# A change to a kernel

A Trainium2 kernel in raw Bass. Each change is traced through the code before it is run; then its result is given, and at the end why.

## The inputs

From the reference program:

~~~python
D_MODEL = 1024
BATCH = 1
SEQ = 256
DEPTH = 1
GDN_HEADS = 8
GDN_HEAD_DIM = 128
GDN_WIDTH = GDN_HEADS * GDN_HEAD_DIM
SSD_HEADS = 16
SSD_HEAD_DIM = 64
SSD_WIDTH = SSD_HEADS * SSD_HEAD_DIM
SSD_GROUPS = 2
SSD_STATE = 128
BC_WIDTH = SSD_GROUPS * SSD_STATE
MIX_WIDTH = GDN_WIDTH + SSD_WIDTH
CONV_K = 7
CHUNK = 64
N_EXPERTS = 16
EXPERT_FF = 512
EC_FACTOR = 2
EPS = 1e-6
DT_MIN = 1e-3
DT_MAX = 0.1
CONV_CH = 3 * GDN_WIDTH + SSD_WIDTH + 2 * BC_WIDTH
GATE_CH = GDN_WIDTH + SSD_WIDTH
SCALAR_CH = 4 * GDN_HEADS + 2 * SSD_HEADS
PROJ_OUT = CONV_CH + GATE_CH + SCALAR_CH
F32 = jnp.float32
DEPTH_2 = 2
BLOCK = 128
NEG = -1e30
MLA_HEADS = 8
MLA_Q_RANK = 256
MLA_KV_RANK = 128
MLA_NOPE = 64
MLA_ROPE = 32
MLA_V = 64
MLA_WIDTH = MLA_HEADS * MLA_V
ROPE_THETA = 10000.0
SWA_HEADS = 8
SWA_KV_HEADS = 2
SWA_GROUP = SWA_HEADS // SWA_KV_HEADS
SWA_HEAD_DIM = 64
SWA_WINDOW = 128
SWA_WIDTH = SWA_HEADS * SWA_HEAD_DIM
SWA_KV_WIDTH = SWA_KV_HEADS * SWA_HEAD_DIM
N_BRANCH = 3
def setup_inputs(seed=0):
    out = dict(first_inputs(seed))
    for name, value in second_inputs(seed + 1).items():
        if name != "x":
            out[name + "_2"] = value
    return out
def setup_inputs(seed=0):
    import zlib
    import numpy as np
    out = dict(_drawn_inputs(seed))
    spreads = {}
    factors = {'conv_b': 3.408,
     'gdn_norm_w': 4.728,
     'ssd_D': 5.606,
     'ssd_norm_w': 3.967,
     'norm2_w': 3.921,
     'b_ada_2': 2.773,
     'g_q_2': 8.0,
     'g_kv_2': 3.103,
     'sink_2': 28.578,
     'lam_k1_2': 8.0,
     'lam_k2_2': 19.842,
     'lam_q2_2': 2.817,
     'g_sub_2': 3.165}
    for name, (base, spread) in spreads.items():
        noise = np.random.default_rng([zlib.crc32(name.encode()), seed]).standard_normal(out[name].shape)
        drawn = base * np.exp(spread * noise) if base else spread * noise
        out[name] = __import__('jax').numpy.asarray(drawn.astype(out[name].dtype))
    for name, factor in factors.items():
        out[name] = (out[name] * factor).astype(out[name].dtype)
    return out
~~~

## The kernel

This version passes the check below. Parts that the changes do not touch are left out, as marked.

~~~python
import math
from contextlib import ExitStack
import concourse.bass as bass
from concourse import mybir
import numpy as np
P = 128
F32 = mybir.dt.float32
F32R = mybir.dt.float32r
ALU = mybir.AluOpType
ACT = mybir.ActivationFunctionType
AX_X = mybir.AxisListType.X
EPS = 1e-6
T = 256
TT = T // P
D = 1024
DK = D // P
GH, GD = 8, 128
# ... lines 18 to 20 left out
CONV_CH = 3 * GH * GD + SH * SP_ + 2 * SG * P
CT = CONV_CH // P
GATE_CH = GH * GD + SH * SP_
# ... lines 24 to 30 left out
NE, CAP, FF = 16, 32, 512
# ... lines 32 to 46 left out
BLK = 4096
RING = 5
COLW = 512
HI = 2048
COPIES = 16
IN_BIAS, IN_GATES, IN_MIXED, IN_TOKENS = RING, RING + 1, RING + 2, RING + 3
FIRST_PLACES = (3, 2, IN_BIAS, IN_GATES, 1, 0, RING - 1, IN_MIXED, IN_TOKENS)
NEXT_PLACES = FIRST_PLACES[:-1]
# ... lines 55 to 64 left out
MODS = 3 * DK
# ... lines 66 to 69 left out
        self.sem, self.names, self.n = sem, names.split(), 0
    def at(self, name, r=0):
        return r * len(self.names) + self.names.index(name) + 1
    def one(self, name):
        due = self.names[self.n % len(self.names)]
        assert due == name, (due, name)
        self.n += 1
        return 1
# ... lines 78 to 86 left out
def constants_mixer():
# ... lines 88 to 90 left out
    parts = [eye, np.ones((P, P)), col >= row, col <= row,
# ... lines 92 to 119 left out
def stream_plan():
    plan = [("w_in", 0, 0, DK, n * COLW, COLW) for n in range((CONV_CH + GATE_CH) // COLW)]
# ... lines 122 to 146 left out
def hybrid_kernel(nc, A, out, scratch):
    plan = stream_plan()
    parts_of = [(n, i, -(-k * w // HI)) for n, (name, _, _, k, _, w) in enumerate(plan) if name in SPLIT
                for i in range(-(-k * w // HI))]
    n1, n2 = (next(n for n, block in enumerate(plan) if block[0] == name) for name in ("w_gate", "w_in_2"))
    slot = [n % 2 if n < n1 else FIRST_PLACES[n - n1] if n < n1 + len(FIRST_PLACES) else NEXT_PLACES[(n - n1 - len(FIRST_PLACES)) % len(NEXT_PLACES)]
            if n < n2 else LAYER_SLOTS[(n - n2) % (RING - 1)] for n in range(len(plan))]
    ctx = ExitStack()
    with ctx:
        def sem(name):
            return ctx.enter_context(nc.semaphore(name))
# ... lines 158 to 163 left out
        bank = [ctx.enter_context(nc.psum_tensor(f"bank{i}", [P, 512], F32)) for i in range(8)]
        ring, ring_r = zip(*[twin(f"ring{i}", BLK) for i in range(RING - 1)])
# ... lines 166 to 183 left out
        n2_rows = sb("n2_rows", DK)
# ... lines 185 to 259 left out
        with ExitStack() as st:
            xn2, xn2_r = twin("xn2", TT, D, where=st)
            with ExitStack() as s2:
                xn2_hi = s2.enter_context(nc.sbuf_tensor("xn2_hi", [P, TT, D], F32R))
# ... lines 264 to 272 left out
            sel = w_hi_r[0][:, 0:TT * NE * CAP].rearrange("p (t n) -> p t n", t=TT)
# ... lines 274 to 276 left out
            xsT = sb("xsT", DK, NE * CAP, where=st)
# ... lines 278 to 281 left out
            halves = {IN_MIXED: (place_half[:], w_hi[1][:]),
# ... lines 283 to 286 left out
            lam = picks.rearrange("p a (l n) -> p (a l n)", l=L2).rearrange("p (a l n) -> p a l n", a=4, l=L2)
            lsum = sb("lsum", 2, L2, where=st)
# ... lines 289 to 332 left out
        landed = [sem(f"landed{i}") for i in range(IN_TOKENS + 1)]
# ... lines 334 to 344 left out
        def parts(block):
            name, i, k0, nk, c0, n = block
            if isinstance(i, tuple):
                return [A[name][0, e].rearrange("(p k) n -> p (k n)", p=P)[:, k0 * n:(k0 + nk) * n] for e in i]
            return [A[name][i].rearrange("(k p) n -> p k n", p=P)[:, k0:k0 + nk, c0:c0 + n]]
# ... lines 350 to 358 left out
        for h, (n, i, m) in enumerate(parts_of):
            name, l, _, _, c0, w = plan[n]
# ... lines 361 to 369 left out
        def part_views(h):
            n, i, m = parts_of[h]
            nk, w = plan[n][3], plan[n][5]
# ... lines 373 to 378 left out
        front_act = Steps(sem("front_act"), "rms n0 n1 n2 n3 n4 n5 n6 n7 beta lnd eg ed")
        front_dve = Steps(sem("front_dve"), "cols xn0 xn1 g gc halves rows done")
# ... lines 381 to 397 left out
        NAT = [(vnat, VT0, t, q) for t in range(TT) for q in range(2)] \
# ... lines 399 to 406 left out
        gdn_pe = [Steps(sem(f"gdn_pe{s}"), "P5 X5 Y5 P6 Y6 u S K2 Q2 u2 o") for s in range(2)]
# ... lines 408 to 411 left out
        ssd_y_pe = Steps(sem("ssd_y_pe"), "y")
# ... lines 413 to 425 left out
        mix_gdn, mix_ssd = Steps(sem("mix_gdn"), "pair"), Steps(sem("mix_ssd"), "mixed")
        delta_norm, token_norm = sem("delta_norm"), sem("token_norm")
        mix_sums = Steps(sem("mix_sums"), "ssd")
        mixT_pe = Steps(sem("mixT_pe"), "bank")
# ... lines 430 to 434 left out
        n_out = next(n for n, block in enumerate(plan) if block[0] == "w_out")
        def wo_piece(q):
            n, at = n_out + q // 4, q % 4 * HI // 2
            return [v[slot[n]][:, at:at + HI // 2].rearrange("p (k n) -> p k n", k=2) for v in (ring, ring_r)] + [wo_home[q % 4]]
# ... lines 439 to 444 left out
        pre_act = Steps(sem("pre_act"), "lam")
        pre_dve = Steps(sem("pre_dve"), "table lam mod g0 g1 g2 g3 f0 f1")
        table_out = sem("table_out")
        rt_act = Steps(sem("rt_act"), "n0 n1 n2 squares exp hi0 hi1")
# ... lines 449 to 451 left out
        gat_pe = Steps(sem("gat_pe"), "k")
        gat_act = Steps(sem("gat_act"), "k")
        sw_pe = Steps(sem("sw_pe"), "bank")
        sw_dve = Steps(sem("sw_dve"), "bank")
# ... lines 456 to 462 left out
        ln_act = Steps(sem("ln_act"), "n0 n1 n2 n3")
# ... lines 464 to 485 left out
        def proj_jobs(b):
# ... lines 487 to 489 left out
            if b == 0:
                return [[("nat", 0, 512, t, [(cqkv[:, t, :], 0, 416, ACT.Copy, 1.0), (zb[:, t, 0:96], 416, 512, ACT.Silu, 1.0)]),
                         ("nat", 0, 416, t, [(zb[:, t, 96:512], 0, 416, ACT.Silu, 1.0)])] for t in range(TT)]
            if b == 1:
                return [[("T", i * 256, 256, None, [(flat(qbT[:, 2 * i:2 * i + 2, :]), 0, 512, ACT.Copy, DS ** -0.5)])
                         for i in range(2)],
                        [("T", 0, 128, None, [(kbT[:, 0, :], 0, 256, ACT.Copy, 1.0)]),
                         ("both", 0, 256, None, [(vb[:, t, :], 256 * t + 128, 256 * t + 256, ACT.Copy, 1.0) for t in range(TT)])],
                        [("nat", 0, 512, t, [(zb[:, t, :], 0, 512, ACT.Silu, 1.0)]) for t in range(TT)]]
            return [[("T", i * 256, 256, None, [(flat(dst[:, 2 * i:2 * i + 2, :]), 0, 512, ACT.Copy, s)]) for i in range(2)]
                    for dst, s in ((qcT, DD ** -0.5), (kcT, 1.0))] + \
                   [[("nat", 0, 512, t, [(vc[:, t, :], 0, 512, ACT.Copy, 1.0)]) for t in range(TT)]]
# ... lines 502 to 521 left out
            return cols[:, c:c + 1]
        block = ctx.enter_context(nc.Block())
        @block.sync
        def _(sp):
            sp.dma_start(xres[:], A["x"][0].rearrange("(t p) d -> p t d", p=P)).then_inc(load_x, 16)
            sp.dma_start(eye[:], A["tri"][:, 0, :]).then_inc(load_eye, 16)
            for i, (name, at, lo, n) in enumerate(ROW_LOADS):
                sp.dma_start(rows[at % P:at % P + n, at // P, :], A[name + "_rows"][lo:lo + n, :]).then_inc(load_rows, 16)
            sp.dma_start(wscal[:], A["w_in"][0].rearrange("(k p) n -> p k n", p=P)[:, :, PROJ - SCAL:PROJ]
                         ).then_inc(load_small, 16)
            for dst, name in ((brow, "dtb"), (arow, "alog"), (drow, "ssd_D")):
                lo = 0
                for part in (A[name] if isinstance(A[name], list) else [A[name]]):
# ... lines 535 to 549 stand in the diff
                    sp.wait_ge(table_out, 16)
                    for q in range(P // COPIES):
# ... lines 552 to 565 stand in the diff
                    for i in range(2):
                        sp.dma_start(w_r[:, :, i * NE:(i + 1) * NE], A["w_router"][0].rearrange("(k p) e -> p k e", p=P)
                                     ).then_inc(load_router, 16)
                    for src, at, n_rows in LATE_ROW_LOADS:
                        sp.dma_start(rows[at - V_GPOST:at - V_GPOST + n_rows, 4, :], src).then_inc(load_late_rows, 16)
                    sp.dma_start(slots[:], A["slots"]).then_inc(load_router, 16)
                    sp.dma_start(n2_rows[:], A["norm2_w"][0].rearrange("(p k) -> p k", p=P)).then_inc(load_router, 16)
            sp.wait_ge(cmb_dve.sem, cmb_dve.at("done1"))
            for i in range(4):
                t, half = i // 2, i % 2
                sp.wait_ge(x_done, i + 1)
                sp.dma_start(out[0, t * P:(t + 1) * P, half * COLW:(half + 1) * COLW], xres[:, t, half * COLW:(half + 1) * COLW]
                             ).then_inc(stored, 16)
            sp.wait_ge(stored, 4 * 16)
        @block.tensor
        def _(pe):
            taken = [0]
            def take(name):
                n = taken[0]
                taken[0] += 1
                got, i, _, nk, _, w = plan[n]
                assert got == name, (got, name)
                pe.wait_ge(landed[slot[n]], arrived(n))
                if not isinstance(i, tuple):
                    return ring[slot[n]][:, 0:nk * w].rearrange("p (k n) -> p k n", k=nk)
                halves_ = halves.get(slot[n]) or [ring[slot[n]][:, j * nk * w:(j + 1) * nk * w] for j in range(2)]
                return [v.rearrange("p (k n) -> p k n", k=nk) for v in halves_]
# ... lines 593 to 598 left out
            def take_split(name):
                n = taken[0]
                taken[0] += 1
                assert plan[n][0] == name and parts_of[part[0]][:2] == (n, 0), (plan[n], name)
                return parts_of[part[0]][2]
            def next_part():
# ... lines 605 to 607 left out
                _, lo, hi = part_views(h)
# ... lines 609 to 613 left out
            def mm(o, lhsT, rhs, start=True, stop=True):
                return release(nc.tensor.matmul(o, lhsT, rhs, start=start, stop=stop))
# ... lines 616 to 623 left out
            for i, n in enumerate(ROWS_IN):
# ... lines 625 to 659 left out
            for n in range(CONV_CH // COLW):
# ... lines 661 to 668 left out
                if n == 1:
                    pe.wait_ge(load_tri, 16)
                    pe.wait_ge(front_dve.sem, front_dve.at("g"))
                    for i, m in enumerate(("fw", "bw", "ones")):
                        last = mm(bank[5][:, i * 96:(i + 1) * 96], TRI[m], g[:].rearrange("p c n -> p (c n)"))
                    last.then_inc(front_pe.sem, front_pe.one("cs"))
                if n == 3:
                    pe.wait_ge(front_dve.sem, front_dve.at("halves"))
# ... lines 677 to 722 left out
            def nat_bank(i):
                dst, t0, t, q = NAT[i]
# ... lines 725 to 791 left out
            for r in range(GH // 2):
# ... lines 793 to 859 left out
                for s in range(2):
                    h = 2 * r + s
                    p_, d_, a_ = gdn_pe[s], gdn_dve[s], gdn_act[s]
                    pe.wait_ge(d_.sem, d_.at("r", r))
                    for i, (c, d) in enumerate(SECOND):
# ... lines 865 to 868 left out
                for s in range(2):
                    h = 2 * r + s
                    p_, d_, a_ = gdn_pe[s], gdn_dve[s], gdn_act[s]
                    pe.wait_ge(a_.sem, a_.at("u", r))
                    pe.wait_ge(d_.sem, d_.at("u2", r))
                    for c, (f, w_) in enumerate(((0, 3), (2, 1))):
# ... lines 875 to 885 left out
            def mix_transposes(i, b):
# ... lines 887 to 890 left out
                if i == 4:
                    pe.wait_ge(mix_ssd.sem, 1)
# ... lines 893 to 899 left out
                last.then_inc(mixT_pe.sem, 1)
            for u in range(8):
# ... lines 902 to 926 left out
                last.then_inc(ssd_y_pe.sem, ssd_y_pe.one("y"))
# ... lines 928 to 945 left out
            for k8 in range(2):
                for half in range(2):
                    take("w_out")
                    for j in range(4):
# ... lines 950 to 963 left out
                        _, w_lo, w_high = wo_piece(q)
                        for t in range(TT):
                            if q == 0 and t == 1:
                                pe.wait_ge(ssdy_dve.sem, 4)
                            for k in range(2):
                                m = DK * k8 + 2 * j + k
                                tokens = slice(t * P, (t + 1) * P)
# ... lines 971 to 978 left out
            pe.wait_ge(load_router, 64)
            pe.wait_ge(rt_act.sem, rt_act.at("n1"))
            logit_sums(0)
            logit_sums(1).then_inc(rt_pe.sem, rt_pe.one("sums"))
            pe.wait_ge(rt_dve.sem, rt_dve.at("sums"))
            for t in range(TT):
                last = mm(bank[4][:, t * NE:(t + 1) * NE], work[:, t * P:(t + 1) * P], same)
            last.then_inc(rt_pe.sem, rt_pe.one("logits"))
            pe.wait_ge(rt_dve.sem, rt_dve.at("aff"))
            for t in range(TT):
                last = tr(bank[5][0:NE, t * P:(t + 1) * P], aff[:, t, :])
            last.then_inc(rt_pe.sem, rt_pe.one("affT"))
            pe.wait_ge(rt_dve.sem, rt_dve.at("mask"))
# ... lines 992 to 1012 stand in the diff
                    for j in range(4):
                        gi, t = 2 * i + j // 2, j % 2
                        last = tr(q4(bank[6 + i], j), selw[:, t, gi * P:(gi + 1) * P])
                    last.then_inc(sw_pe.sem, 1)
            def norm_rows():
                pe.wait_ge(pre_dve.sem, pre_dve.at("mod"))
                pe.wait_ge(sw_dve.sem, 2)
                for i in range(6):
                    if i >= 2:
                        pe.wait_ge(pre_dve.sem, pre_dve.at(f"g{i - 2}"))
                    for j in range(4):
                        l, k = i // 2, 4 * (i % 2) + j
                        col = modc[:, l * MODS + 2 * DK + k:l * MODS + 2 * DK + k + 1] if l < L2 else cols[:, V_FN + k:V_FN + k + 1]
# ... lines 1026 to 1032 left out
            def combine_next():
                if combined[0] == (0, 0):
                    pe.wait_ge(pre_dve.sem, pre_dve.at("f1"))
# ... lines 1036 to 1039 left out
            for gi in range(NE // EG):
                if gi:
                    pe.wait_ge(ex_dve.sem, ex_dve.at("h", gi - 1))
                for pair in range(2):
                    for i_block, (name, k0) in enumerate(pair_order(gi * EG + 2 * pair)):
                        o = ("w_gate", "w_up").index(name)
                        w = take(name)
                        for k in range(DK // 2):
                            if gi == pair == 0 and i_block in (0, 2):
                                pe.wait_ge(gat_act.sem, k0 + k + 1)
                            for i in range(2):
                                j = 2 * pair + i
                                e = gi * EG + j
                                last = mm(bank[o][j * CAP:(j + 1) * CAP, :], xsT[:, k0 + k, e * CAP:(e + 1) * CAP],
# ... lines 1054 to 1066 stand in the diff
                for j in range(4):
                    last = tr(q4(bank[2], j), hid[:, gi % 2, j::FF // P])
                last.then_inc(ex_pe.sem, ex_pe.one("hT"))
                pe.wait_ge(ex_act.sem, ex_act.at("hT", gi))
                if gi:
                    pe.wait_ge(ex_dve.sem, ex_dve.at("y0", gi - 1))
                    pe.wait_ge(ex_act.sem, ex_act.at("y1", gi - 1))
                for pair in range(2):
                    for k0 in range(0, FF // P, 2):
                        w = take("w_down")
                        for half in range(2):
                            for k in range(2):
                                for i in range(2):
                                    j = 2 * pair + i
                                    at = (k0 + k) * P + j * CAP
                                    last = mm(bank[4 + half][j * CAP:(j + 1) * CAP, :], hidT[:, gi % 2, at:at + CAP],
                                              w[i][:, k, half * 512:(half + 1) * 512], k0 + k == 0, k0 + k == FF // P - 1)
                            if pair and k0:
# ... lines 1085 to 1093 left out
            def at(pair, *index):
                return [v[index] for v in pair]
            every = slice(None)
            def job_bank(ahead=0):
                n = pj_pe.n + ahead
                _, j = branch_of(n)
# ... lines 1100 to 1102 left out
            def channel_job(w, n, o):
                for i in range(n // P):
                    for k in range(DK):
                        last = mm3(o[:, i * T:(i + 1) * T], at(w, every, k, slice(i * P, (i + 1) * P)), at(xs, every, k),
                                   k == 0, k == DK - 1)
                last.then_inc(pj_pe.sem, pj_pe.one("job"))
            def gate_sums(w, t, c, o):
                for k in range(DK):
                    last = mm3(o[:, c * T:(c + 1) * T], at(xs, every, k, slice(t * P, (t + 1) * P)), at(w, every, k),
# ... lines 1112 to 1130 left out
            def first_jobs(l, t, sections):
# ... lines 1132 to 1134 left out
                for ws, (kind, lo, n, _, _) in zip(sections, proj_jobs(0)[t]):
# ... lines 1136 to 1140 left out
                    for c in range(m):
                        if t == 0:
                            ws.append(next_part())
                        for k in range(DK):
                            if ws is sections[0] and c == 0 and k == DK // 2:
                                pe.wait_ge(xs_dve.sem, xs_dve.at(f"x{2 * t + 1}", l))
                            last = mm3(o[:, c * n // m:(c + 1) * n // m], at(xs, every, k, slice(t * P, (t + 1) * P)), at(ws[c], every, k),
# ... lines 1148 to 1153 left out
            for l in range(L2):
# ... lines 1155 to 1159 left out
                for b in range(3):
# ... lines 1161 to 1164 left out
                    for section in proj_jobs(b)[1:] if b else []:
                        m = take_split("w_in_2")
                        if section[0][0] == "T" and m > 1:
                            for _, _, n, _, _ in section:
# ... lines 1169 to 1171 left out
                        elif m == 1:
                            w = next_part()
                            for kind, lo, n, t, _ in section:
                                o = job_bank()
                                for i in range(1 if kind == "T" else TT):
                                    for k in range(DK):
                                        if kind == "T":
                                            ops_ = at(w, every, k, slice(0, P)), at(xs, every, k)
                                        else:
                                            ops_ = at(xs, every, k, slice(i * P, (i + 1) * P)), at(w, every, k)
# ... lines 1182 to 1184 left out
                        else:
                            o = [job_bank(), job_bank(1)]
                            for c in range(m):
                                w = next_part()
                                n = section[0][2] // m
                                for t in range(TT):
                                    for k in range(DK):
                                        last = mm3(o[t][:, c * n:(c + 1) * n], at(xs, every, k, slice(t * P, (t + 1) * P)),
# ... lines 1193 to 1196 left out
                    if b == 0:
# ... lines 1198 to 1226 left out
                        for i in range(8):
                            src = qm if i < 4 else kf
# ... lines 1229 to 1233 left out
                            last.then_inc(tq_pe.sem, tq_pe.one("bank"))
# ... lines 1235 to 1307 left out
                        last.then_inc(ot_pe.sem, ot_pe.one("bank"))
# ... lines 1309 to 1325 left out
                        last.then_inc(ot_pe.sem, ot_pe.one("bank"))
# ... lines 1327 to 1352 left out
                        last.then_inc(yt_pe.sem, yt_pe.one("bank"))
# ... lines 1354 to 1372 left out
        def _(act):
# ... lines 1374 to 1378 left out
            def f(o, i, fn, scale=1.0, bias=0.0, **kw):
                return nc.scalar.activation(o, i, fn, scale=scale, bias=bias, **kw)
# ... lines 1381 to 1404 left out
            def conv_silu(n):
                if n in conv_mine(True):
                    act.wait_ge(conv_pool.sem, conv_mine(True).index(n) + 1)
                else:
                    act.wait_ge(conv_dve.sem, conv_mine(False).index(n) + 1)
# ... lines 1410 to 1413 left out
            def inverse_norms(i0):
# ... lines 1415 to 1419 left out
                if i0 == 0:
                    act.wait_ge(front_dve.sem, front_dve.at("gc"))
                    f(lnd[:], lnd[:], ACT.Ln).then_inc(front_act.sem, front_act.one("lnd"))
                    f(eg[:], gc[:], ACT.Exp).then_inc(front_act.sem, front_act.one("eg"))
                    f(ed[:], ed[:], ACT.Exp).then_inc(front_act.sem, front_act.one("ed"))
                for i in range(i0, i0 + 4):
                    f(nsq[i], nsq[i], ACT.Exp, scale=-0.5).then_inc(norm_act.sem, 1)
            act.wait_ge(margins, 1)
            for n in range(CT):
# ... lines 1429 to 1438 left out
                if n in conv_mine(True):
                    if conv_mine(True).index(n):
                        act.wait_ge(conv_pool.sem, conv_mine(True).index(n))
# ... lines 1442 to 1458 left out
            def nat_copy(i):
                dst, t0, t, q = NAT[i]
# ... lines 1461 to 1465 left out
                f(o, v, ACT.Copy).then_inc(nat_out.sem, 1)
# ... lines 1467 to 1501 left out
            for r in range(GH // 2):
                if r:
                    delta_squares(r - 1)
                def each():
                    for s in range(2):
                        yield s, 2 * r + s, gdn_pe[s], gdn_dve[s], gdn_act[s], gdn_pool[s]
                def rows_out(n):
                    act.wait_ge(ada_pe.sem, ada_pe.at("rows", n))
                    f(ntmp[:, n % 2, :], bank[6][:], ACT.Copy).then_inc(ada_act.sem, ada_act.one("rows"))
# ... lines 1511 to 1514 left out
                for s, h, p_, d_, a_, o_ in each():
                    act.wait_ge(p_.sem, p_.at("X5", r))
                    f(X[s], bank[1 + 3 * s][:].rearrange("p (i n) -> p i n", i=4), ACT.Copy).then_inc(a_.sem, a_.one("X5"))
                rows_out(n2_)
                for s, h, p_, d_, a_, o_ in each():
                    act.wait_ge(p_.sem, p_.at("Y6", r))
                    f(Y[s], bank[2 + 3 * s][:].rearrange("p (i n) -> p i n", i=4), ACT.Copy).then_inc(a_.sem, a_.one("Y6"))
                for s, h, p_, d_, a_, o_ in each():
                    act.wait_ge(d_.sem, d_.at("us", r))
                    f(U[s][:, 0:2, :], bank[6 + s][:, 0:2 * P].rearrange("p (i n) -> p i n", i=2), ACT.Copy
                      ).then_inc(a_.sem, a_.one("u"))
                for s, h, p_, d_, a_, o_ in each():
                    act.wait_ge(p_.sem, p_.at("S", r))
                    f(LT[:, h, 2:4, :], bank[3 * s][:, 0:2 * P].rearrange("p (i n) -> p i n", i=2), ACT.Copy
                      ).then_inc(a_.sem, a_.one("S"))
                for s, h, p_, d_, a_, o_ in each():
                    act.wait_ge(p_.sem, p_.at("Q2", r))
                    for i, (c, d) in enumerate(((1, 0), (0, 1))):
                        last = f(QS[s][:, c, :], bank[6 + s][:, i * P:(i + 1) * P], ACT.Copy,
                                 scale=eg[:, c, d * GH + h:d * GH + h + 1])
                    last.then_inc(a_.sem, a_.one("Q2"))
            def ssd_exps(u):
# ... lines 1537 to 1539 left out
                for d in range(2):
                    for j in range(2):
                        for c in range(TT):
                            n, h = slice((2 * j + c) * P, (2 * j + c + 1) * P), d * SH + 2 * u + j
                            last = f(EE[u % 2][:, d, n], bank[1 + u % 2 + 3 * d][:, n], ACT.Exp, bias=lnd[:, c, h:h + 1])
                last.then_inc(ssd_exp.sem, ssd_exp.one("unit"))
            def state_copy(v):
                act.wait_ge(ssds_pe.sem, ssds_pe.at("h", v))
                f(hst[v % 2], bank[3][:], ACT.Copy).then_inc(ssds_act.sem, 1)
            ssd_exps(0)
            act.wait_ge(ssdh_pe.sem, 1)
            f(cbs.rearrange("p g n -> p (g n)"), bank[0][:], ACT.Copy).then_inc(ssdh_act.sem, ssdh_act.one("cb"))
# ... lines 1552 to 1555 left out
            def mix_copy(i):
                act.wait_ge(mixT_pe.sem, i + 1)
# ... lines 1558 to 1560 left out
                if i < 4:
                    last = f(mixT_hi[0][:, 2 * i:2 * i + 2, :], b[:].rearrange("p (a n) -> p a n", a=2), ACT.Copy,
                             scale=cols[:, V_GDN:V_GDN + 1])
                else:
                    for j in range(2):
                        v = V_SSD + 2 * (i - 4) + j
                        last = f(mixT_hi[1][:, 2 * (i - 4) + j, :], b[:, j * T:(j + 1) * T], ACT.Copy, scale=cols[:, v:v + 1])
                last.then_inc(mixT_act.sem, 1)
            def out_high(q):
                act.wait_ge(landed[slot[n_out + q // 4]], arrived(n_out + q // 4))
                act.wait_ge(wo_read, q - 3)
                raw_, _, hi = wo_piece(q)
                f(hi, raw_, ACT.Copy).then_inc(wo_hi.sem, wo_hi.one("piece"))
# ... lines 1574 to 1598 left out
            def token_squares(q):
                half, t = q // 2, q % 2
                act.wait_ge(out_dve.sem, q + 1)
                return f(xn2[:, t, half * COLW:(half + 1) * COLW], xres[:, t, half * COLW:(half + 1) * COLW], ACT.Square,
                         scale=1.0 / math.sqrt(D), accum_out=small[:, q:q + 1])
            def token_copies(b):
                act.wait_ge(rt_pe.sem, rt_pe.at(f"x{b}"))
                for j in range(2):
                    k = 2 * b + j
                    last = f(xT[:, k, :], bank[b][:, j * T:(j + 1) * T], ACT.Copy, scale=cols[:, V_N2 + k:V_N2 + k + 1])
                last.then_inc(rt_act.sem, rt_act.one(f"n{b}"))
            token_squares(0)
            token_squares(1)
            token_copies(0)
            token_copies(1)
            token_squares(2)
            token_copies(2)
            token_squares(3).then_inc(rt_act.sem, rt_act.one("squares"))
            act.wait_ge(token_norm, 1)
            def high_part(t):
                f(xn2[:, t, :], xres[:, t, :], ACT.Copy, scale=small[:, 6 + t:7 + t])
                f(xn2_hi[:, t, :], xres[:, t, :], ACT.Copy, scale=small[:, 6 + t:7 + t]).then_inc(rt_act.sem, rt_act.one(f"hi{t}"))
            act.wait_ge(rt_dve.sem, rt_dve.at("max"))
            for t in range(TT):
                last = f(aff[:, t, :], aff[:, t, :], ACT.Exp, scale=small[:, 6 + t:7 + t], accum_out=stat[:, 2 + t:3 + t])
# ... lines 1624 to 1632 stand in the diff
                act.wait_ge(ex_pe.sem, ex_pe.at("gate", gi))
                if gi >= 2:
                    act.wait_ge(ex_pe.sem, ex_pe.at("hT", gi - 2))
                f(hid[:, gi % 2, :], bank[0][:], ACT.Silu).then_inc(ex_act.sem, ex_act.one("silu"))
                act.wait_ge(ex_pe.sem, ex_pe.at("hT", gi))
                f(hidT[:, gi % 2, :], bank[2][:], ACT.Copy).then_inc(ex_act.sem, ex_act.one("hT"))
                act.wait_ge(ex_pe.sem, ex_pe.at("y1", gi))
                f(ysb[gi][:, 512:1024], bank[5][:], ACT.Copy).then_inc(ex_act.sem, ex_act.one("y1"))
            warm(ACT.Sqrt)
            def combine_squares(t):
                act.wait_ge(cmb_dve.sem, cmb_dve.at(f"h{t}"))
                link(f(hid[:].rearrange("p a n -> p (a n)"), xres[:, t, :], ACT.Square, accum_out=small[:, 8 + t:9 + t]))
                rms(small[:, 8 + t:9 + t], small[:, 10 + t:11 + t], D).then_inc(cmb_act.sem, cmb_act.one(f"t{t}"))
            def do_job(job):
                act.wait_ge(pj_pe.sem, pj_act.n + 1)
                o = bank_of(pj_act.n)
                for dst, lo, hi, fn, s in job[4]:
                    last = f(dst, o[:, lo:hi], fn, scale=s)
# ... lines 1651 to 1659 left out
            def ln_copies(l, t):
                for i in range(2):
                    act.wait_ge(ln_pe.sem, ln_pe.at(f"x{2 * t + i}", l))
                    for j in range(4):
                        k = 4 * i + j
                        last = f(xT[:, k, t * P:(t + 1) * P], bank[2 * t + i][:, j * P:(j + 1) * P], ACT.Identity,
                                 scale=s_col[:, l, k:k + 1], bias=modc[:, l * MODS + k:l * MODS + k + 1])
                    last.then_inc(ln_act.sem, ln_act.one(f"n{2 * t + i}"))
            def latent_squares(t):
                act.wait_ge(pj_act.sem, pj_act.n)
                for i, (lo, n) in enumerate(((0, RQ), (RQ, RKV))):
# ... lines 1671 to 1679 left out
            for l in range(L2):
                for b in range(3):
# ... lines 1682 to 1702 left out
                    if b == 0:
                        act.wait_ge(mp_pe.sem, mp_pe.at("c0", l))
                        for i in range(2):
                            v = V_GQ + 2 * l + i
                            last = f(cqT[:, i, :], bank[0][:, i * T:(i + 1) * T], ACT.Copy, scale=cols[:, v:v + 1])
                        last.then_inc(mp_act.sem, mp_act.one("c0"))
                        act.wait_ge(mp_pe.sem, mp_pe.at("c1", l))
                        f(cqT[:, 2, :], bank[1][:, 0:T], ACT.Copy, scale=cols[:, V_GKV + l:V_GKV + l + 1]
                          ).then_inc(mp_act.sem, mp_act.one("c1"))
                        for dst, widths in ((qm, ((0, 512), (512, 256))), (kvm, ((0, 512), (512, 512)))):
                            for t in range(TT):
                                for lo, n in widths:
                                    do_job((0, 0, 0, 0, [(dst[:, t, lo:lo + n], 0, n, ACT.Copy, 1.0)]))
                        warm(ACT.Exp)
                        for i in range(8):
                            act.wait_ge(tq_pe.sem, 8 * l + i + 1)
                            dst = qmT if i < 4 else kmT
                            f(dst[0:QK_M, 2 * (i % 4):2 * (i % 4) + 2, :], bank[i % 2][0:QK_M, :].rearrange("p (a n) -> p a n", a=2),
                              ACT.Copy).then_inc(tq_act.sem, tq_act.one("bank"))
                        if n_b:
                            act.wait_ge(bo_dve.sem, 4 * n_b)
                        for t in range(TT):
                            act.wait_ge(gt_pe.sem, groups(n_b) + t + 1)
                            f(gs[:, t, 0:512], bank[2 + t][:], ACT.Tanh, scale=0.5).then_inc(gt_act.sem, gt_act.one("group"))
                    def token_extras(t):
                        r = 2 * n_b + t
                        if b == 1:
                            act.wait_ge(un_max.sem, 8 * n_b + 4 * t + 4)
                            f(smx[:, t, :], smx[:, t, :], ACT.Exp).then_inc(to_act.sem, to_act.one("t"))
# ... lines 1732 to 1738 left out
                    def heads_out(i):
# ... lines 1740 to 1744 left out
                        f(o, bank[4 + i][:].rearrange("p (a n) -> p a n", a=o.shape[1]), ACT.Copy,
                          scale=g_sub[:, l:l + 1] if b == 2 else 1.0).then_inc(ot_act.sem, ot_act.one("bank"))
# ... lines 1747 to 1750 left out
                    def gates_out(half):
                        if n_b:
                            act.wait_ge(bo_dve.sem, 4 * n_b)
                        for t in range(TT):
                            act.wait_ge(gt_pe.sem, groups_end(n_b) - 4 + 2 * half + t + 1)
                            f(gs[:, t, half * 512:(half + 1) * 512], bank[6 + t][:], ACT.Tanh, scale=0.5
                              ).then_inc(gt_act.sem, gt_act.one("group"))
                    for it in range(UNITS + 1):
                        if it < UNITS:
# ... lines 1760 to 1765 left out
                            for m in range(2):
                                src = bank[u % 2][:, m * T:(m + 1) * T] if b == 0 else prob[:, u % 2, m, :]
# ... lines 1768 to 1772 left out
                        if it >= 1:
# ... lines 1774 to 1778 left out
                            f(probT[:, u % 2, 0:w_], bank[2 + u % 2][:, 0:w_], ACT.Copy).then_inc(un_pT.sem, un_pT.one("unit"))
# ... lines 1780 to 1799 left out
                      ).then_inc(yt_act.sem, yt_act.one("bank"))
# ... lines 1801 to 1816 left out
        def _(dve):
# ... lines 1818 to 1856 left out
            def decay_sums():
# ... lines 1858 to 1865 left out
                tt(gl, gc[:], gh.bitcast(F32), ALU.subtract).then_inc(front_dve.sem, front_dve.one("halves"))
# ... lines 1867 to 2006 left out
            def ssd_out(u):
# ... lines 2008 to 2010 left out
                dve.wait_ge(ssd_y_pe.sem, ssd_y_pe.at("y", u))
# ... lines 2012 to 2036 left out
                last.then_inc(mixT_dve.sem, mixT_dve.one("bank"))
# ... lines 2038 to 2043 left out
            for u in range(8):
                if u >= 2:
                    dve.wait_ge(ssd_y_pe.sem, ssd_y_pe.at("y", u - 2))
# ... lines 2047 to 2096 left out
            last.then_inc(mix_ssd.sem, mix_ssd.one("mixed"))
# ... lines 2098 to 2106 left out
            tt(table[0:n, :], bank[2][0:n, :], rel_c[0:n, 2 * T:4 * T], ALU.add
               ).then_inc(pre_dve.sem, pre_dve.one("table"))
# ... lines 2109 to 2133 left out
            src = bank[5][0:NE, 0:T]
            for i in range(CAP // 8):
                dst = work if i % 2 == 0 else affT
                link(nc.vector.max(best[0:NE, :], src[0:NE, :]))
                link(nc.vector.match_replace(dst[0:NE, :], best[0:NE, :], src[0:NE, :], -1.0))
                src = dst
# ... lines 2140 to 2147 left out
            for t in range(TT):
                tt(sv[t], lg[:, t, :].unsqueeze(2).to_broadcast(tec), slots[:].unsqueeze(1).to_broadcast(tec), ALU.is_equal
                   ).then_inc(rt_dve.sem, rt_dve.one(f"sel{t}"))
# ... lines 2151 to 2157 left out
            nc.vector.tensor_reduce(lsum[:].rearrange("p a l -> p (a l)"), lam[:, 0:2].rearrange("p a l n -> p (a l) n"),
                                    AX_X, ALU.add).then_inc(pre_dve.sem, pre_dve.one("lam"))
            link(tt(modc[:], modc[:], cols[:, V_BADA:V_BADA + L2 * MODS], ALU.add))
            dve.wait_ge(pre_act.sem, pre_act.at("lam"))
# ... lines 2162 to 2169 left out
            last.then_inc(pre_dve.sem, pre_dve.one("mod"))
            for i in range(2):
                dve.wait_ge(sw_pe.sem, i + 1)
                nc.vector.tensor_copy(selwT[:, 2 * i:2 * i + 2, :], bank[6 + i][:].rearrange("p (a n) -> p a n", a=2)
                                      ).then_inc(sw_dve.sem, 1)
            for gi in range(NE // EG):
# ... lines 2176 to 2179 left out
                if gi == 2:
                    for i, name in enumerate(("g0", "g1", "g2", "g3", "f0", "f1")):
# ... lines 2182 to 2184 left out
                        nc.vector.tensor_copy(v, bank[7 if i % 2 == 0 else 3][:]).then_inc(pre_dve.sem, pre_dve.one(name))
# ... lines 2186 to 2201 left out
            dve.wait_ge(pre_dve.sem, pre_dve.at("f1"))
# ... lines 2203 to 2350 left out
                        ins.then_inc(os_dve.sem, os_dve.one("bank"))
# ... lines 2352 to 2393 left out
                        dve.wait_ge(w2_act.sem, w2_act.at(("half", "rms")[half] + str(t), l))
# ... lines 2395 to 2416 left out
        def _(pool):
# ... lines 2418 to 2436 left out
            for d, dst in ((0, Uin), (1, Uraw)):
                one = bass.AP(tensor=blocks.tensor, offset=d * SQ * SQ, ap=[[2 * SQ * SQ, 64], [1, SQ * SQ]])
                pool.dma_start(dst[64 * d:64 * d + 64, :], one).then_inc(blocks_in, 16)
# ... lines 2440 to 2462 left out
            for v in range(4):
                gi, c = v // 2, v % 2
                col = 2 * GH + c * SH + gi * 8
                for s in range(2):
                    pool.wait_ge(gdn_pe[s].sem, gdn_pe[s].at("K2", v))
# ... lines 2468 to 2482 left out
            pool.wait_ge(landed[slot[n_out]], arrived(n_out))
            for q in range(4):
                raw_, _, hi = wo_piece(q)
# ... lines 2486 to 2504 left out
            pool.wait_ge(mixT_pe.sem, 8)
            pool.wait_ge(pre_dve.sem, pre_dve.at("table"))
# ... lines 2507 to 2519 left out
            for i, n in enumerate(("q1", "q2", "k1", "k2")):
                pool.dma_start(lam[:, i], A[f"lam_{n}_2"].unsqueeze(0).to_broadcast([P, L2, DD])).then_inc(load_att, 16)
            for o, src in ((rot[:], A["att"][:, 0:TT * ROPE].rearrange("p (t n) -> p t n", t=TT)),
                           (sink[:], A["sink_2"].unsqueeze(0).to_broadcast([P, L2, HS]))):
                pool.dma_start(o, src).then_inc(load_att, 16)
            pool.wait_ge(sw_pe.sem, 2)
            for q in range(2 * len(parts_of)):
                n = parts_of[q // 2][0]
                raw_, _, hi = piece(q)
                if q % 2 == 0:
                    pool.wait_ge(landed[slot[n]], arrived(n))
# ... lines 2531 to 2533 left out
                    elif home == "q0":
                        pool.wait_ge(*block_free(max(m for m in range(n2) if slot[m] == RING - 1)))
                    if plan[n][0] == "w_out_2" and home == "q0" or home == "p":
                        pool.wait_ge(un_V.sem, 8 * (3 * plan[n][1] + (3 if home == "q0" else 0)))
                    if home == "g":
                        pool.wait_ge(bo_dve.sem, 12 * plan[n][1])
# ... lines 2540 to 2568 left out
~~~

## The check

Each version is built for the chip and then run in the instruction-level simulator with its race detector on. The run must end, and the outputs must be finite and agree with the reference within bounds. A version can fail by a data race, a semaphore race, a deadlock, NaN or inf, wrong values, a read of memory that it has not written, or a refusal by the build. The simulator fills memory that was never written with NaN and refuses most reads of bytes that still belong to an earlier tile. The race detector takes semaphore waits and drains, with what follows from them, as order. Queue order serves between TensorE's matmuls and transposes, except in the row-tile case below; on another engine it does not order a compute instruction's write after an earlier compute instruction's read, whatever the distance. It also counts as data races, when nothing orders them, two engines on one PSUM bank and 32-partition quadrant, reads included; two matmuls from different row tiles of one tiling mode into one bank and quadrant; and two Pool instructions in which different Q7 cores both read or both write the same 16 partitions, the cores being counted from each operand's start partition. A wait on an engine's compute instruction covers its earlier compute instructions. Most reads of SBUF or PSUM bytes last written under another tensor's name are refused, padding included.

## Change 1, to the kernel above

~~~diff
--- before.py
+++ after.py
@@ -535,15 +535,28 @@
                     n = part.shape[-1]
                     sp.dma_start(dst[:, lo:lo + n], part.to_broadcast([P, n])).then_inc(load_small, 16)
                     lo += n
-            for n, (name, _, _, nk, _, w) in enumerate(plan):
+            def load(n, only=None):
+                _, i_, _, nk, _, w = plan[n]
+                for i, src in enumerate(parts(plan[n])):
+                    if only in (None, i):
+                        if slot[n] in halves:
+                            dst = halves[slot[n]][i]
+                        else:
+                            dst = ring[slot[n]][:, i * nk * w:(i + 1) * nk * w]
+                        if not isinstance(i_, tuple):
+                            dst = dst.rearrange("p (k n) -> p k n", k=nk)
+                        sp.dma_start(dst, src).then_inc(landed[slot[n]], 16)
+            in_mixed, in_tokens = (n1 + FIRST_PLACES.index(place_) for place_ in (IN_MIXED, IN_TOKENS))
+            for n in range(len(plan)):
+                if n1 <= n < n1 + 3:
+                    continue
                 if slot[n] in slot[:n]:
                     sp.wait_ge(*block_free(max(m for m in range(n) if slot[m] == slot[n])))
-                if n == n1:
-                    sp.wait_ge(mix_ssd.sem, 1)
+                if n == n1 + 3:
+                    sp.wait_ge(mixT_pe.sem, 8)
+                    load(in_mixed, 0)
                 if n >= n1 and slot[n] in (RING - 1, IN_MIXED) and slot[n] not in slot[n1:n]:
                     sp.wait_ge(out_pe.sem, 4)
-                if n >= n1 and slot[n] == IN_GATES and slot[n] not in slot[n1:n]:
-                    sp.wait_ge(mixT_pe.sem, 8)
                 if slot[n] == IN_TOKENS:
                     sp.wait_ge(rt_pe.sem, rt_pe.at("sums"))
                 if n == n2 + 3:
@@ -552,14 +565,17 @@
                         falling = bass.AP(tensor=tables.tensor, offset=P - 1 - q * COPIES,
                                           ap=[[(HS + HD) * 2 * T - 1, COPIES], [2 * T, HS + HD], [1, BIAS_W]])
                         sp.dma_start(bias[q * COPIES:(q + 1) * COPIES], falling).then_inc(bias_in, 16)
-                for i, src in enumerate(parts(plan[n])):
-                    if slot[n] in halves:
-                        dst = halves[slot[n]][i]
-                    else:
-                        dst = ring[slot[n]][:, i * nk * w:(i + 1) * nk * w]
-                    if not isinstance(plan[n][1], tuple):
-                        dst = dst.rearrange("p (k n) -> p k n", k=nk)
-                    sp.dma_start(dst, src).then_inc(landed[slot[n]], 16)
+                load(n, {in_mixed: 1, in_tokens: 0}.get(n))
+                if n == n_out + 1:
+                    for s in range(2):
+                        sp.wait_ge(gdn_pe[s].sem, gdn_pe[s].at("o", GH // 2 - 1))
+                    load(n1)
+                    sp.wait_ge(ssd_y_pe.sem, 8)
+                    load(n1 + 1)
+                    load(in_tokens, 1)
+                if n == n_out + 2:
+                    sp.wait_ge(mix_ssd.sem, 1)
+                    load(n1 + 2)
                 if n == 0:
                     sp.dma_start(tri[:], A["tri"]).then_inc(load_tri, 16)
                 if n == 1:
@@ -992,21 +1008,25 @@
             for t in range(TT):
                 last = tr(bank[4][:, t * NE:(t + 1) * NE], seqs[0:NE, t * P:(t + 1) * P])
             last.then_inc(rt_pe.sem, rt_pe.one("posn"))
-            def gather(k0):
+            def gather(k0, half):
                 for k in range(k0, k0 + 4):
-                    if k >= 4:
-                        pe.wait_ge(gat_act.sem, k - 3)
+                    q = DK * half + k
+                    o, picked = bank[4 + q % 4][:, 0:T], slice(half * T, (half + 1) * T)
+                    if q >= 4:
+                        pe.wait_ge(gat_act.sem, q - 3)
+                    if q == DK + 2:
+                        pe.wait_ge(sw_dve.sem, 2)
                     for t in range(TT):
-                        if k == 0:
+                        if q == 0:
                             pe.wait_ge(rt_dve.sem, rt_dve.at("sel1"))
-                        mm(bank[4 + k % 4][:], xn2_hi[:, t, k::DK], sel[:, t, :], t == 0, False)
+                        mm(o, xn2_hi[:, t, k::DK], sel[:, t, picked], t == 0, False)
                     for t in range(TT):
-                        if k == 0:
+                        if q == 0:
                             pe.wait_ge(rt_pool.sem, t + 1)
-                        last = mm(bank[4 + k % 4][:], xn2_r[:, t, k::DK], sel[:, t, :], False, t == TT - 1)
+                        last = mm(o, xn2_r[:, t, k::DK], sel[:, t, picked], False, t == TT - 1)
                     last.then_inc(gat_pe.sem, 1)
             pe.wait_ge(rt_act.sem, rt_act.at("hi1"))
-            gather(0)
+            gather(0, 0)
             def select_weights():
                 pe.wait_ge(rt_dve.sem, rt_dve.at("selw"))
                 for i in range(2):
@@ -1054,13 +1074,15 @@
                                           w[i][:, k, :], k0 + k == 0, k0 + k == DK - 1)
                         block_read()
                         if gi == pair == 0 and i_block == 1:
-                            gather(4)
+                            gather(4, 0)
                         if gi == NE // EG - 1:
                             combine_next()
                         if pair and k0:
                             last.then_inc(ex_pe.sem, ex_pe.one(("gate", "up")[o]))
                     if gi == 0 and pair == 0:
                         select_weights()
+                        gather(0, 1)
+                        gather(4, 1)
                 if gi == 2:
                     norm_rows()
                 pe.wait_ge(ex_dve.sem, ex_dve.at("h", gi))
@@ -1624,9 +1646,11 @@
             last.then_inc(rt_act.sem, rt_act.one("exp"))
             high_part(0)
             high_part(1)
-            for k in range(DK):
-                act.wait_ge(gat_pe.sem, k + 1)
-                f(xsT[:, k, :], bank[4 + k % 4][:], ACT.Copy, scale=n2_rows[:, k:k + 1]).then_inc(gat_act.sem, 1)
+            for q in range(2 * DK):
+                half, k = q // DK, q % DK
+                act.wait_ge(gat_pe.sem, q + 1)
+                f(xsT[:, k, half * T:(half + 1) * T], bank[4 + q % 4][:, 0:T], ACT.Copy, scale=n2_rows[:, k:k + 1]
+                  ).then_inc(gat_act.sem, 1)
             act.wait_ge(pre_dve.sem, pre_dve.at("lam"))
             f(lsum[:], lsum[:], ACT.Exp).then_inc(pre_act.sem, pre_act.one("lam"))
             for gi in range(NE // EG):
~~~

### Trace

1. The hunks in order.
   - SP `load(n, only)`: wraps the old load body; touches `ring`, `halves`, `landed[slot[n]]`.
   - SP loop: skips `n1..n1+2`; drops the `mix_ssd` wait at `n1` and the IN_GATES wait on `mixT_pe`; adds a `mixT_pe` wait and `load(in_mixed, 0)` at `n1+3`.
   - SP after a load: `load(n, {in_mixed: 1, in_tokens: 0}.get(n))`; at `n_out+1` it loads `n1`, `n1+1` and `in_tokens` part 1; at `n_out+2` it loads `n1+2` behind `mix_ssd`.
   - PE `gather(k0, half)`: half of `sel`'s columns per call, banks 4 to 7, columns 0 to 255, a new `sw_dve` wait at `q == DK + 2`.
   - PE expert loop: `gather(4, 0)` inside, `gather(0, 1)` and `gather(4, 1)` after `select_weights()`.
   - ACT: sixteen copies into `xsT` instead of eight, on `gat_pe` and `gat_act`.

2. `load`: with `only=None` both parts go out, each adding 16 to `landed`. FIRST_PLACES gives `n1` slot 3, `n1+1` slot 2, `n1+2` IN_BIAS, `n1+3` IN_GATES, `n1+7` IN_MIXED and `n1+8` IN_TOKENS. For IN_MIXED part 0 goes early and part 1 at its own trip, for IN_TOKENS the reverse, so each part is issued once. Can a consumer start on one part? Each part adds 16, so the slot's total is unchanged at 32. `arrived(n)` is left out; if it counts both parts, as the old two-DMA load required, 16 alone does not satisfy it.

3. Can SP's new order hang? At `n_out+1` it waits for `gdn_pe[s].at("o", 3)` = 3·11+11 = 44 and `ssd_y_pe` 8. The PE loops over `r` and `u` precede `take("w_out")`, and by plan order they take only blocks before `n_out`. At `n_out+2` it waits for `mix_ssd`, which DVE raises after its `u` loop with no use of `n_out+3` in the printed lines. At `n1+3`, `mixT_pe` 8 comes from transposes issued before the last `w_out` products. No cycle shows here.

4. Are the destinations free that early? IN_BIAS keeps the `mix_ssd` wait. Slots 2 and 3 and the second tokens half now rest on PE progress alone. Which mixer tensors alias `ring[2]`, `ring[3]` and `halves[IN_TOKENS]` stands in left-out lines, so a late ACT or DVE reader can be neither shown nor excluded. This stays open as a lesser risk. The `continue` drops no other hook: none of the printed ones sits at `n1`, `n1+1` or `n1+2`.

5. Gather operands. `sel` holds TT×512 columns; `picked` is 0:256 or 256:512, the output `[128, 256]` F32 fills 1 KiB of a 2 KiB bank, and four matmuls form each group with start on `t == 0` of the first pair. The ACT source `bank[4 + q % 4][:, 0:T]` matches, as does `xsT[:, k, half * T:(half + 1) * T]`. Shapes and operands close.

6. Bank reuse, first trips. q = 0..3 use banks 4..7 with no `gat_act` wait, as the earlier four did. q = 4..7 wait for `gat_act` 1..4, the copies that emptied the same banks. Then `select_weights` writes banks 6 and 7: has ACT finished with q = 6 and 7? `if gi == pair == 0 and i_block in (0, 2)` waits for `gat_act` at `k0 + k + 1`. Assuming `pair_order` gives k0 = 4 at block 2, the last value is 8, met before `select_weights`. That closes the reuse on PE.

7. Does pair 0 need the second half? Groups `gi = 0` use experts 0 to 3 and columns e·32 below 128; `gi = 1` ends at 256. Columns 256 upward belong to `gi = 2` and 3. So half 1 is needed later, and its placement after `select_weights` is consistent with the data.

8. Middle trips. q = 8 goes to bank 4 after `gat_act` 5, q = 9 to bank 5 after `gat_act` 6. q = 10 wants bank 6, which `select_weights` has just filled, and first executes `pe.wait_ge(sw_dve.sem, 2)`. The intent is to let DVE copy banks 6 and 7 into `selwT`. Question: can DVE reach these copies while PE stands here?

9. DVE's printed order near them: `tensor_reduce(lsum ...)` raises `pre_dve` "lam"; then comes `dve.wait_ge(pre_act.sem, pre_act.at("lam"))`; then `pre_dve` "mod"; and only afterwards `dve.wait_ge(sw_pe.sem, i + 1)` with the two `selwT` copies that raise `sw_dve`. So `sw_dve` 1 and 2 both lie behind `pre_act` 1. The Trainium skill's architecture page gives each engine its own instruction stream and program counter, so DVE does not step past this wait to the copies.

10. Who raises `pre_act`? Its `Steps` has the single name "lam", and the `f(lsum[:], lsum[:], ACT.Exp)` that raises it stands in ACT's stream after the whole `for q in range(2 * DK)` loop. Trip q waits for `gat_pe` at q + 1, so ACT leaves the loop only after `gat_pe` = 16.

11. Counts at the standstill. PE has issued q = 0..9, so `gat_pe` stops at 10. ACT copies q = 0..9, brings `gat_act` to 10, and at q = 10 waits for `gat_pe` 11. PE at q = 10 waits for `sw_dve` 2, which is 0. DVE waits for `pre_act` 1, which is 0. PE waits on DVE, DVE on ACT, ACT on PE.

12. Could another line break the ring? PE's `sw_dve` wait precedes the q = 10 matmuls in the same queue, and `gat_pe` is raised only by the last matmul of each q. With the old eight trips ACT needed only `gat_pe` 8, all issued before `select_weights`, so the Exp came free of `sw_dve`. The doubled ACT loop has put `pre_act` behind products that themselves need `sw_dve`. ACT's `act.wait_ge(pre_dve.sem, pre_dve.at("lam"))` is met by DVE and offers no way out.

13. Last trips, q = 12..15, would reuse banks 4..7 behind `gat_act` 9..12 and look sound, but are never issued.

14. Weighing: the cycle of PE, ACT and DVE holds on every schedule and needs no left-out line. The early loads into slots 2 and 3 remain a possible, unproven overlap. The forecast is a hang at the eleventh gather group, whether found in the simulator or before it.

Verdict before the run: it deadlocks (chance of passing: 3 in 100).

### Result

The version deadlocked.

~~~text
DeadlockException: Deadlock detected!
simulate(): machine quiescent with 67 timeline(s) still parked — deadlock:
  core 0 I-11128: parked on SemWait { wait: SyncWait { sync_type: semaphore, id: 108, ant_name: Some("landed3"), wait_mode: sem_ge_imm, wait_value: Some(208), wait_reg: None }, receive_overhead_ns: 35 }
  core 0 I-178: parked on SemWait { wait: SyncWait { sync_type: semaphore, id: 114, ant_name: Some("used"), wait_mode: sem_ge_imm, wait_value: Some(34), wait_reg: None }, receive_overhead_ns: 0 }
  core 0 I-2102: parked on SemWait { wait: SyncWait { sync_type: semaphore, id: 212, ant_name: Some("sw_dve"), wait_mode: sem_ge_imm, wait_value: Some(2), wait_reg: None }, receive_overhead_ns: 29 }
[cut]
~~~

## Trying a fix

Steps 8 to 11 found this fault: I-2102's `sw_dve` 2 is the PE wait at q = 10. `landed3` 208 and `used` 34 likely follow from it; the message is cut. The repair must finish the sixteen gathers and their copies before `select_weights`, which also keeps `sw_pe` after them.

~~~diff
--- before.py
+++ after.py
@@ -1015,6 +1015,4 @@
                     if q >= 4:
                         pe.wait_ge(gat_act.sem, q - 3)
-                    if q == DK + 2:
-                        pe.wait_ge(sw_dve.sem, 2)
                     for t in range(TT):
                         if q == 0:
@@ -1030,4 +1028,5 @@
             def select_weights():
                 pe.wait_ge(rt_dve.sem, rt_dve.at("selw"))
+                pe.wait_ge(gat_act.sem, 2 * DK)
                 for i in range(2):
                     for j in range(4):
@@ -1081,7 +1080,7 @@
                             last.then_inc(ex_pe.sem, ex_pe.one(("gate", "up")[o]))
                     if gi == 0 and pair == 0:
-                        select_weights()
                         gather(0, 1)
                         gather(4, 1)
+                        select_weights()
                 if gi == 2:
                     norm_rows()
~~~

Trips 8 to 15 now need only `gat_act` 5 to 12, so ACT reaches 16 and raises `pre_act`. The wait for 16 frees banks 6 and 7 before the transposes, and Pool's `sw_pe` 2 again follows every read of `sel`, which likely shares bytes with the split pieces. The open risk is the early loads into slots 2, 3 and the tokens half, whose earlier readers stand in left-out lines; a pass is more likely than not. Chance of passing: 80 in 100.

The patched version passed the check.

The run confirms that the cycle is gone; the patched version was not run on a chip. Half 1 stays after the products of pair 0 in the first group, but its overlap with the `selwT` copies is given up. "must finish the sixteen gathers" is too strong: to open the ring it is enough that ACT issues the Exp before it waits for the products behind `sw_dve`, or that DVE issues the `selwT` copies before its `pre_act` wait. Either move alone would leave Pool's `sw_pe` 2 ahead of half 1's reads of `sel`. That `sel` "likely shares bytes" with the pieces is a guess at left-out lines.

## Why change 1 failed

The rule comes from the code: waits in one engine's stream block what follows. Before the change, every product that ACT's gather loop awaited preceded `select_weights()`, so the Exp depended on nothing behind it. A chip would hang as well: the Trainium skill's PSUM page gives ScalarE and VectorE strict FIFO queues and has matmuls start in program order, and its architecture page lets engines synchronize only through semaphores.

The trace in hindsight. The forecast was right, and for the real cause: steps 8 to 11 decided it and hold. Steps 2, 3, 4 and 6 rested in part on left-out lines: `arrived`, the placing of the transposes, the aliases of slots 2 and 3 and of the tokens half, and `pair_order`. Step 4 leaves out the first half of IN_MIXED, which also goes out earlier, behind `mixT_pe` 8 instead of `out_pe` 4. No step follows Pool's `pool.wait_ge(sw_pe.sem, 2)`, which in change 1 does not cover half 1's reads of `sel`; whether that was a second fault rests on left-out lines. The early loads that step 4 doubts are unchanged in the patched version, and its pass settles that for the simulator alone. The same pass shows that the `gather` trips of step 13 run, now before `select_weights()`.

To carry over. When a loop on one engine is made to wait for more, or a new wait is put into another engine's stream, check every signal emitted after that loop or wait: follow what the awaited engine itself needs before it can raise the semaphore.
